# A change to a kernel

A Trainium2 kernel in raw Bass. Each change is traced through the code before it is run; then its result is given, and at the end why.

## The inputs

From the reference program:

~~~python
D_MODEL = 1024
BATCH = 1
SEQ = 512
DEPTH = 2
HEAD_DIM = 64
N_MIXERS = 4
N_HEADS_TOTAL = D_MODEL // HEAD_DIM
G = N_HEADS_TOTAL // N_MIXERS
HW = G * HEAD_DIM
MIX_WIDTH = N_MIXERS * HW
Q_BLOCK = 128
MOBA_BLOCK = 256
MOBA_TOPK = 3
MOBA_QCHUNK = 64
MLA_Q_RANK = D_MODEL // 4
MLA_KV_RANK = D_MODEL // 8
MLA_NOPE_DIM = HEAD_DIM
MLA_ROPE_DIM = HEAD_DIM // 2
MLA_V_DIM = HEAD_DIM
ROPE_THETA = 10000.0
DIL_PAIRS = ((128, 1), (512, 4), (2048, 16))
N_ALIBI_HEADS = 2 * G
D_FF = 256 * (-(-(8 * D_MODEL) // (3 * 256)))
RMS_EPS = 1e-6
NEG_INF = -1e30
MIX_SPLIT_WIDTHS = (HW, HW, HW, HW, HW, HW, G, MLA_Q_RANK, MLA_KV_RANK, MLA_ROPE_DIM, HW, HW, HW)
IN_WIDTH = sum(MIX_SPLIT_WIDTHS)
SPLIT_POINTS = tuple(int(v) for v in np.cumsum(MIX_SPLIT_WIDTHS)[:-1])
kernel_name = 'hymba_style_moba_fox_mla_dilated_macaron'
_drawn_inputs = setup_inputs
def setup_inputs(seed: int = 0) -> dict:
    key = jax.random.key(seed)
    ks = jax.random.split(key, 18)
    f32 = jnp.float32
    L, D = DEPTH, D_MODEL
    def w(k, shape, fan_in):
        return jax.random.normal(k, shape, f32) * fan_in ** -0.5
    def gain(k, shape):
        return 1.0 + 0.1 * jax.random.normal(k, shape, f32)
    return {
        'x': jax.random.normal(ks[0], (BATCH, SEQ, D), f32),
        'norm_ffn1': gain(ks[1], (L, D)),
        'ffn1_gate': w(ks[2], (L, D, D_FF), D),
        'ffn1_up': w(ks[3], (L, D, D_FF), D),
        'ffn1_down': w(ks[4], (L, D_FF, D), D_FF),
        'norm_mix': gain(ks[5], (L, D)),
        'w_in': w(ks[6], (L, D, IN_WIDTH), D),
        'forget_bias': jax.random.uniform(ks[7], (L, G), f32, 1.0, 4.0),
        'mla_q_norm': gain(ks[8], (L, MLA_Q_RANK)),
        'mla_kv_norm': gain(ks[9], (L, MLA_KV_RANK)),
        'w_uq': w(ks[10], (L, MLA_Q_RANK, G * (MLA_NOPE_DIM + MLA_ROPE_DIM)), MLA_Q_RANK),
        'w_ukv': w(ks[11], (L, MLA_KV_RANK, G * (MLA_NOPE_DIM + MLA_V_DIM)), MLA_KV_RANK),
        'w_out': w(ks[12], (L, MIX_WIDTH, D), MIX_WIDTH),
        'norm_ffn2': gain(ks[13], (L, D)),
        'ffn2_gate': w(ks[14], (L, D, D_FF), D),
        'ffn2_up': w(ks[15], (L, D, D_FF), D),
        'ffn2_down': w(ks[16], (L, D_FF, D), D_FF),
        'norm_final': gain(ks[17], (D,)),
    }
def setup_inputs(seed=0):
    import zlib
    import numpy as np
    out = dict(_drawn_inputs(seed))
    spreads = {}
    factors = {'mla_q_norm': 5.824, 'mla_kv_norm': 3.174}
    for name, (base, spread) in spreads.items():
        noise = np.random.default_rng([zlib.crc32(name.encode()), seed]).standard_normal(out[name].shape)
        drawn = base * np.exp(spread * noise) if base else spread * noise
        out[name] = __import__('jax').numpy.asarray(drawn.astype(out[name].dtype))
    for name, factor in factors.items():
        out[name] = (out[name] * factor).astype(out[name].dtype)
    return out
~~~

## The kernel

This version passes the check below. Parts that the changes do not touch are left out, as marked.

~~~python
from contextlib import ExitStack
import numpy as np
import concourse.bass as bass
from concourse import mybir
F32 = mybir.dt.float32
F32R = mybir.dt.float32r
ALU = mybir.AluOpType
ACT = mybir.ActivationFunctionType
P = 128
D = 1024
T = 512
DEPTH = 2
KD = D // P
QT = T // P
HD = 64
G = 4
HW = G * HD
FF = 256 * (-(-(8 * D) // (3 * 256)))
KF = FF // P
Q_RANK, KV_RANK, ROPE = D // 4, D // 8, HD // 2
EPS = 1e-6
# ... lines 22 to 28 stand in the diff
CKV = CQ + Q_RANK
CKR = CKV + KV_RANK
DQ = CKR + ROPE
DK, DV = DQ + HW, DQ + 2 * HW
BLK = 256
GU_STEPS = FF // BLK
DN_K = (8, 8, KF - 16)
DN_PAIRS = D // BLK
DN_STEPS = 3 * DN_PAIRS // 2
FFN_STEPS = GU_STEPS + DN_STEPS
MIX_STEPS = 8
LAYER_STEPS = 2 * FFN_STEPS + MIX_STEPS
MIX0, FFN2 = FFN_STEPS, FFN_STEPS + MIX_STEPS
MIX_HEAD_OUTS = 14
MIX_OUTS = 30
U_FFN1, U_MIX, U_LQ, U_LKV = 0, 1, 2, 3
U_VT = {"C": 4, "A": 6, "B": 10, "D": 14}
U_OT = {"C": 8, "A": 12, "B": 16, "D": 18}
U_FFN2 = 20
LAYER_USES = 21
NORMS = 5
N_FFN1, N_MIX, N_LQ, N_LKV, N_FFN2 = range(NORMS)
LAYER_X = 3 * KD
ORDER = "CABD"
ROWS = {"A": 0, "B": 2, "C": 4, "D": 6}
# ... lines 54 to 64 left out
TRI = [P * i * (i + 1) // 2 for i in range(QT + 1)]
TRT = [0, T, 2 * T, 2 * T - P]
def mix_out(s, p, o=0):
    base = {0: 0, 1: 4}.get(s, 14 + 4 * (s - 2))
# ... lines 69 to 74 stand in the diff
    return [slots[m] for slots, m in ((LATER, n - 1), (SCORED, n)) if m in slots]
def head_out(n):
    return ORDER[n // G], n % G
def raw_dmas(slot, s):
    return s + 1 + (slot == 1) * (s >= MIX0) + (s >= MIX0 + 1)
def build(nc, a, out):
    ctx = ExitStack()
    with ctx:
        def sb(name, shape, dt=F32):
            return ctx.enter_context(nc.sbuf_tensor(name, shape, dt))
        def sem(name):
            return ctx.enter_context(nc.semaphore(name))
        x = sb("x", [P, KD, T])
        xg_hi = sb("xg_hi", [P, KD, T], F32R)
# ... lines 89 to 91 left out
        lo = [sb(f"panel_lo{p}", [P, 8 * P], F32R) for p in range(4)]
        rs = sb("rs", [P, T])
        tmp = [sb(f"tmp{j}", [P, T]) for j in range(2)]
        act = [sb(f"act{j}", [P, T]) for j in range(2)]
        sel = sb("sel", [P, G, P], F32R)
        dec = sb("dec", [P, T], F32R)
        tab = [sb(f"tab{j}", [P, T]) for j in range(2)]
# ... lines 99 to 105 stand in the diff
        fbias = sb("fbias", [P, DEPTH])
        gate = sb("gate", [P, T])
        sel_col = sb("sel_col", [P, G])
        start = -(-nc.sbuf_base // 32) * 32
        sb("region", [P, 2 * KF * T])
        def at(name, offset, shape, dt=F32):
            return nc.alloc_sbuf_tensor_at(name, shape, dt, offset=start + 4 * offset)
        x_rows = at("x_rows", 0, [P, QT, D])
        y_rows = at("y_rows", 0, [P, QT, D])
        gain_rows = at("gain_rows", QT * D, [P, P])
# ... lines 116 to 122 left out
        lat_sq = at("lat_sq", 9 * T, [P, 3, T])
        lat_rs = at("lat_rs", 12 * T, [P, 2, T])
        rot = at("rot", 14 * T, [P, 2, T])
        o1 = 2 * KD * T
        q1 = at("q1", o1, [P, G, T])
        k1 = at("k1", o1 + 4 * T, [P, G, T])
# ... lines 129 to 135 left out
        o_rows = at("o_rows", o2 + 4 * TRI[QT], [P, QT, HW])
        QKV = {"C": (q1, k1, v1), "B": (q1, k1, v1), "A": (q2, k2, v2), "D": (q2, k2, v2)}
        k_misc = at("k_misc", o1 + 14 * T, [P, T])
# ... lines 139 to 145 stand in the diff
        gain_full = sem("gain_full")
        turned = sem("turned")
        raw_in = [sem(f"raw_in{r}") for r in range(2)]
        hi_ready = sem("hi_ready")
        lo_ready = sem("lo_ready")
# ... lines 151 to 153 left out
        x_ready = sem("x_ready")
        xg_hi_ready = sem("xg_hi_ready")
        xg_lo_ready = sem("xg_lo_ready")
        sq_ready = sem("sq_ready")
        sq_summed = sem("sq_summed")
        small_full = sem("small_full")
        small_free = sem("small_free")
        ln_done = sem("ln_done")
        guess = sem("guess")
        newton = sem("newton")
        rs_ready = sem("rs_ready")
# ... lines 165 to 170 left out
        lat_sq_ready = sem("lat_sq_ready")
        lat_hi_ready = sem("lat_hi_ready")
        lat_lo_ready = sem("lat_lo_ready")
        lat_summed = sem("lat_summed")
# ... lines 175 to 180 stand in the diff
        s_full = sem("s_full")
        logits_ready = sem("logits_ready")
        exp_ready = sem("exp_ready")
# ... lines 184 to 231 left out
        def each_piece(how, dst, src):
            if how[0] == "h":
                return [(dst(how)[:, k], src[:, k]) for k in range(how[1])]
# ... lines 235 to 258 stand in the diff
                    sp.dma_start(d, s).then_inc(raw_in[r], 16)
            def cols(w, l, c, n=BLK):
                tiles = w.shape[1] // P
                at_ = slice(c, c + n) if isinstance(c, int) else bass.ds(c, n)
                return w.rearrange("l (k p) n -> p (l k) n", p=P)[:, bass.ds(l * tiles, tiles), at_]
            def ffn_in(l, s0, name):
                with sp.Fori(0, GU_STEPS) as i:
                    for r, w in enumerate(("gate", "up")):
                        block_in(l, s0 + i, r, [cols(a[f"{name}_{w}"], l, i * BLK)], [rawv(r, KD, 0, BLK)])
                for b in range(3 * DN_PAIRS):
                    pair, third = b // 3, b % 3
                    src = cols(a[f"{name}_down"], l, pair * BLK)[:, 8 * third:8 * third + DN_K[third], :]
# ... lines 271 to 292 left out
            for d in range(KD):
                sp.wait_ge(y_ready, d + 1)
                sp.dma_start(out.rearrange("o (q p) d -> p (o q) d", p=P)[:, :, P * d:P * (d + 1)],
                             y_rows[:, :, P * d:P * (d + 1)]).then_inc(y_out, 16)
# ... lines 297 to 313 stand in the diff
                w_hi, w_lo = pan(hi[p], kp + k, width), pan(lo[p], kp + k, width)
                for j in range(k):
                    for t, (w, v) in enumerate(((w_hi, rhs_hi), (w_hi, rhs_lo), (w_lo, rhs_hi))):
                        mm = pe.matmul(dst, w[:, kp + j, col:col + n], v[:, k0 + j, :],
                                       start=first and j == 0 and t == 0, stop=last and j == k - 1 and t == 2)
                return mm
# ... lines 320 to 328 stand in the diff
                    pe.wait_ge(xg_lo_ready, l * LAYER_X + KD * nth + j + 1)
                    mm = products(dst, p, 1, xg_hi, xg_lo, j == 0, j == KD - 1, k0=j, kp=j)
                return mm
            def ffn(l, s0, nth, use):
                def gate_up(i, first=False):
                    for p in range(4):
# ... lines 335 to 343 left out
                        if first and p == 0:
                            pe.wait_ge(sq_summed, (l * 3 + nth + 1) * (KD - 1))
# ... lines 346 to 349 left out
                for b in range(3 * DN_PAIRS):
# ... lines 351 to 353 left out
                    for h in range(2):
                        p = 2 * (b % 2) + h
                        panel_ready(l, s0 + GU_STEPS + b // 2, p)
                        if third == 0 and pair:
                            pe.wait_ge(x_ready, l * LAYER_X + KD * (nth + 1) + 2 * pair + h - 1)
                        products(bank[4 + h][:], p, DN_K[third], a_hi, a_lo, third == 0, third == 2,
                                 k0=8 * third).then_inc(panel_used, 1)
            def project(l, m, p, ks=range(KD)):
                j = mix_out(m, p)
                b, former = out_bank(j)
                n = 2 * ROPE + G if (m, p) == (0, 3) else P
                if ks[0] == 0:
                    panel_ready(l, MIX0 + m, p)
                    if former >= 0:
                        pe.wait_ge(out_free, l * MIX_OUTS + former + 1)
                mm = products(bank[b][0:n, :], p, len(ks), xg_hi, xg_lo, ks[0] == 0, ks[-1] == KD - 1, n=n,
                              k0=ks[0], kp=ks[0])
                if ks[-1] == KD - 1:
                    mm.then_inc(panel_used, 1)
            def project_out(l, d, ks):
                p = d % 4
                if ks[0] == 0:
                    panel_ready(l, MIX0 + 6 + d // 4, p)
                    if d >= 4:
                        pe.wait_ge(x_ready, l * LAYER_X + 2 * KD + d - 3)
# ... lines 379 to 382 left out
            def up_project(l, p):
# ... lines 384 to 386 left out
                for o in range(4):
                    b, former = out_bank(mix_out(1, p, o))
                    pe.wait_ge(out_free, l * MIX_OUTS + former + 1)
                    mm = products(bank[b][:], p, k, lat_hi, lat_lo, True, True, col=P * o, width=2 * HW, k0=k0)
                    mm.then_inc(panel_used if o == 3 else up_full, 1)
# ... lines 392 to 403 stand in the diff
                q, k, _ = QKV[mixer]
                r0, rows, tile = (0, HD + ROPE, h) if mixer == "C" else (HD * (h % 2), HD, h // 2)
                e = 4 * n + i
# ... lines 407 to 411 left out
                dst = bank[S_BANK[i % 2]][:, 0:w]
# ... lines 413 to 416 left out
            def turn_probs(l, n, kts):
                for kt in kts:
                    for i in range(kt, QT):
                        dst, c = (PT_ODD, TRT[kt] - TRT[1] - P * kt) if kt % 2 else (PT_EVEN, 0)
                        last = pe.transpose(dst[:, c + P * i:c + P * (i + 1)],
                                            prob[n % 2][:, TRI[i] + P * kt:TRI[i] + P * (kt + 1)], ident[:])
                last.then_inc(pt_full, 1)
            def weigh_values(l, n):
# ... lines 425 to 428 left out
                if h == 0:
                    pe.wait_ge(small_free, l * LAYER_USES + U_VT[mixer] + 2)
                if n:
                    pe.wait_ge(o_ready, l * HEADS + n)
                for i in range(QT):
                    for kt in range(i + 1):
                        c = TRT[kt] + P * (i - kt)
                        last = pe.matmul(O_BANK[:, HD * i:HD * (i + 1)], probT[n % 2][:, c:c + P],
                                         v[:, kt, HD * h:HD * (h + 1)], start=kt == 0, stop=kt == i)
                last.then_inc(o_full, 1)
            def turn_values(l, mixer, pair):
# ... lines 440 to 445 left out
                for q in range(QT):
                    last = pe.transpose(SMALL[:, P * q:P * (q + 1)], tmp[pair][:, P * q:P * (q + 1)], ident[:])
                last.then_inc(small_full, 1)
            def turn_outputs(l, mixer, pair, dst=SMALL):
# ... lines 450 to 452 left out
                for q in range(QT):
                    last = pe.transpose(dst[:, P * q:P * (q + 1)],
                                        o_rows[:, q, P * pair:P * (pair + 1)], ident[:])
                last.then_inc(small_full, 1)
# ... lines 457 to 461 left out
            def attend(l, n):
# ... lines 463 to 469 left out
                    turn_probs(l, n - 1, [1, 3])
                if n >= 2:
                    weigh_values(l, n - 2)
# ... lines 473 to 478 stand in the diff
                first_products(l, 1, bank[0][:], 0).then_inc(panel_used, 1)
                pe.wait_ge(sq_summed, (l * 3 + 2) * (KD - 1))
                sum_squares(l, U_MIX, act[0][:])
                for p in (1, 2, 3):
# ... lines 483 to 491 stand in the diff
                project(l, 2, 0)
                for n in range(HEADS):
                    for i in range(QT):
                        if n in SCORED:
                            project(l, *SCORED[n], ks=range(2 * i, 2 * i + 2))
# ... lines 497 to 511 left out
                pe.wait_ge(small_free, l * LAYER_USES + U_OT["D"] + 2)
# ... lines 513 to 517 left out
            pe.wait_ge(sq_summed, (3 * DEPTH + 1) * (KD - 1))
            pe.wait_ge(small_free, DEPTH * LAYER_USES)
            pe.matmul(SMALL[:], ones[:], act[0][:], start=True, stop=True).then_inc(small_full, 1)
            for d in range(KD):
# ... lines 522 to 524 left out
                for q in range(QT):
                    last = pe.transpose(bank[d % 2][:, P * q:P * (q + 1)], tmp[d % 2][:, P * q:P * (q + 1)], ident[:])
                last.then_inc(z_turned, 1)
        @block.scalar
        def _(sc):
            def split_hi(l, s, p, step=None):
                step = s if step is None else step
                sc.wait_ge(panel_used, l * (4 * LAYER_STEPS) + step * 4 + p + 1)
                r = p // 2
                sc.wait_ge(raw_in[r], l * (16 * raw_dmas(r, LAYER_STEPS - 1)) + step * 16
                           + 16 * (raw_dmas(r, s) - s))
                for how, src in pieces(s, p):
                    for d, v in each_piece(how, lambda h_: place(hi[p], h_), src):
                        last = sc.activation(d, v, ACT.Copy)
                last.then_inc(hi_ready, 1)
            def x_tile(m, d, g):
                sc.wait_ge(x_ready, m * KD + d + 1)
                sc.activation(xg_hi[:, d, :], x[:, d, :], ACT.Copy, scale=gain[:, g]).then_inc(xg_hi_ready, 1)
                if d >= 3:
                    sc.wait_ge(sq_summed, m * (KD - 1) + d - 2)
# ... lines 545 to 555 stand in the diff
                        split_hi(l, following, p, step)
                        f = l * (2 * KF) + (KF if s0 else 0) + i * 2 + p % 2 + 1
                        if first and p == 0:
                            norm_guess(l, nrm)
                        if p < 2:
                            sc.wait_ge(gated, f)
                            sc.activation(tmp[p][:], tmp[p][:], ACT.Silu).then_inc(silu_ready, 1)
                        else:
                            sc.wait_ge(a_ready, f)
                            sc.activation(a_hi[:, bass.ds(i * 2 + p - 2, 1), :],
                                          act[p - 2][:].unsqueeze(1), ACT.Copy).then_inc(a_hi_ready, 1)
# ... lines 567 to 570 left out
                for b in range(3 * DN_PAIRS):
                    s = s0 + GU_STEPS + b // 2
                    for h in range(2):
                        if s + 1 < s0 + FFN_STEPS or after:
                            split_hi(l, s + 1, 2 * (b % 2) + h)
                        if b % 3 == 2:
# ... lines 577 to 583 stand in the diff
                    sc.wait_ge(o_full, l * HEADS + n - 1)
                sc.activation(probT[n % 2][:, TRT[1]:TRT[1] + T], PT_ODD[:], ACT.Copy).then_inc(pt_odd, 1)
            def outputs_hi(l, mixer, pair, src=SMALL):
                sc.wait_ge(small_full, l * LAYER_USES + U_OT[mixer] + pair + 1)
                sc.activation(mix_hi[:, ROWS[mixer] + pair, :], src[:], ACT.Copy).then_inc(mix_hi_ready, 1)
            def table_in(which, j):
                sc.dma_start(tab[j][:], a["c_tables"][which]).then_inc(tab_in[j], 16)
# ... lines 591 to 602 stand in the diff
                ffn(l, 0, 0, N_FFN1, True)
                table_in(1, 0)
                table_in(2, 1)
                for p in range(4):
                    split_hi(l, MIX0 + 1, p)
                    if p == 0:
# ... lines 609 to 618 stand in the diff
                for n in range(HEADS + 1):
                    if n < HEADS:
                        for i in range(QT):
                            sc.wait_ge(logits_ready, l * (4 * HEADS) + 4 * n + i + 1)
                            pr = prob[n % 2][:, TRI[i]:TRI[i + 1]]
                            sc.activation(pr, pr, ACT.Exp, scale=-1.0, bias=neg_max[:, n % 2, i:i + 1],
                                          accum_out=row_sum[:, n % 4, i:i + 1]).then_inc(exp_ready, 1)
# ... lines 626 to 634 left out
                    if n == 1:
                        sc.wait_ge(gate_step, l * 9 + 2)
                        g_ = gate[0:G, :]
                        sc.activation(g_, g_, ACT.Exp).then_inc(gate_exp, 1)
                        sc.wait_ge(gate_exp, l * 2 + 1)
                        sc.activation(g_, g_, ACT.Ln, bias=ones[0:G, 0:1]).then_inc(gate_exp, 1)
# ... lines 641 to 651 left out
            for d in range(KD):
                sc.wait_ge(z_turned, d + 1)
                sc.activation(y_rows[:, :, P * d:P * (d + 1)],
                              bank[d % 2][:].rearrange("p (q c) -> p q c", q=QT), ACT.Copy).then_inc(y_ready, 1)
        @block.gpsimd
        def _(po):
            def add_squares(m):
                for d in range(1, KD):
                    po.wait_ge(sq_ready, m * KD + d + 1)
                    if d > 1:
                        po.wait_ge(sq_summed, m * (KD - 1) + d - 1)
                    po.tensor_tensor(act[0][:], act[0][:], tmp[d % 2][:], ALU.add).then_inc(sq_summed, 1)
            def ffn(l, second, nth, nrm):
                with po.Fori(0, GU_STEPS) as i:
                    for j in range(2):
                        po.wait_ge(rs_ready, l * NORMS + nrm + 1)
                        po.wait_ge(silu_ready, l * (2 * KF) + (KF if second else 0) + i * 2 + j + 1)
                        po.tensor_tensor(tmp[j][:], tmp[j][:], rs[:], ALU.mult).then_inc(silu_scaled, 1)
                add_squares(l * 3 + nth + 1)
            add_squares(0)
            with po.Fori(0, DEPTH) as l:
                ffn(l, False, 0, N_FFN1)
                po.wait_ge(lat_sq_ready, l * 3 + 2)
                po.tensor_tensor(lat_sq[:, 0, :], lat_sq[:, 0, :], lat_sq[:, 1, :], ALU.add).then_inc(lat_summed, 1)
                for j in range(2):
                    po.wait_ge(out_free, l * MIX_OUTS + mix_out(1, 2, 2 + j) + 1)
                    po.wait_ge(tab_in[j], l * 80 + 16)
                    po.tensor_tensor(rot[:, j, :], rot[:, j, :], tab[j][:], ALU.mult).then_inc(rope_mul, 1)
# ... lines 680 to 682 left out
        def _(dv):
            def split_lo(l, s, p, step=None):
                step = s if step is None else step
                dv.wait_ge(hi_ready, l * (4 * LAYER_STEPS) + step * 4 + p + 1)
                for how, src in pieces(s, p):
                    for (d, v), (h_, _) in zip(each_piece(how, lambda q: place(lo[p], q), src),
                                               each_piece(how, lambda q: place(hi[p], q), src)):
                        last = dv.tensor_tensor(d, v, h_.bitcast(F32), ALU.subtract)
                last.then_inc(lo_ready, 1)
            def x_lo(nth, d, g):
                dv.wait_ge(xg_hi_ready, nth + 1)
                dv.scalar_tensor_tensor(xg_lo[:, d, :], x[:, d, :], gain[:, g], xg_hi[:, d, :].bitcast(F32),
                                        ALU.mult, ALU.subtract).then_inc(xg_lo_ready, 1)
            def x_tile(l, src, nth, d, g, half):
                dv.scalar_tensor_tensor(x[:, d, :], src[:], half, x[:, d, :], ALU.mult, ALU.add
# ... lines 698 to 716 stand in the diff
                def gate_up(i, following, step, first=False):
                    for p in range(4):
                        if first and p == 0:
                            norm(l, nrm, D, rs[:])
                        j, f = p % 2, l * (2 * KF) + (KF if s0 else 0) + i * 2 + p % 2 + 1
                        panel_done(l, s0 + i, p)
                        if p < 2:
                            dv.tensor_tensor(tmp[j][:], bank[p][:], rs[:], ALU.mult).then_inc(gated, 1)
                        else:
                            dv.wait_ge(silu_scaled, f)
                            dv.tensor_tensor(act[j][:], bank[p][:], tmp[j][:], ALU.mult).then_inc(a_ready, 1)
                        split_lo(l, following, p, step)
                        if p >= 2:
                            dv.wait_ge(a_hi_ready, f)
                            dv.tensor_tensor(a_lo[:, bass.ds(i * 2 + j, 1), :], act[j][:].unsqueeze(1),
                                             a_hi[:, bass.ds(i * 2 + j, 1), :].bitcast(F32),
                                             ALU.subtract).then_inc(a_lo_ready, 1)
# ... lines 734 to 747 left out
            def emptied(l, o, dst, src, by):
                dv.tensor_tensor(dst, src, by, ALU.mult).then_inc(out_free, 1)
            def values_turned(l, mixer, pair):
                dv.wait_ge(small_full, l * LAYER_USES + U_VT[mixer] + pair + 1)
                dv.tensor_copy(QKV[mixer][2][:, :, P * pair:P * (pair + 1)],
                               SMALL[:].rearrange("p (q c) -> p q c", q=QT)).then_inc(small_free, 1)
            def outputs_lo(l, mixer, pair, src=SMALL):
                dv.wait_ge(mix_hi_ready, l * KD + 2 * ORDER.index(mixer) + pair + 1)
                row = ROWS[mixer] + pair
                dv.tensor_tensor(mix_lo[:, row, :], src[:], mix_hi[:, row, :].bitcast(F32), ALU.subtract
                                 ).then_inc(small_free, 1)
# ... lines 759 to 763 left out
            def latents_and_rotary_key(l):
                for p in range(4):
                    if p == 0:
                        norm(l, N_MIX, D, rs[:])
                    panel_done(l, MIX0, p)
                    if p < 3:
# ... lines 770 to 776 stand in the diff
                    else:
                        n = 2 * ROPE + G
                        emptied(l, p, k_misc[0:n, :], bank[p][0:n, :], rs[0:n, :])
                        split_lo(l, MIX0 + 1, p)
                        dv.wait_ge(out_free, l * MIX_OUTS + p + 1)
                        for j in range(2):
                            dv.wait_ge(tab_in[j], l * 80 + 16)
                        dv.tensor_tensor(k_rot[0:ROPE, :], k_misc[0:ROPE, :], tab[0][0:ROPE, :], ALU.mult
                                         ).then_inc(rope_in, 1)
# ... lines 786 to 794 stand in the diff
                    for o in range(4):
                        j = mix_out(1, p, o)
                        src = bank[out_bank(j)[0]]
# ... lines 798 to 810 left out
                for h in range(G):
                    r = slice(ROPE * h, ROPE * (h + 1))
                    dv.tensor_tensor(q1[HD:HD + ROPE, h, :], rot[r, 0, :], rot[r, 1, :], ALU.add).then_inc(rope_done, 1)
            def project(l, m, p):
                panel_done(l, MIX0 + m, p)
                name = DEST[m, p]
# ... lines 817 to 844 stand in the diff
                if mixer in "AD":
                    table = tab[n % 2]
                dv.wait_ge(s_full, 4 * n + i + 1)
                w = P * (i + 1)
                dv.tensor_tensor_reduce(prob[n % 2][:, TRI[i]:TRI[i + 1]], bank[S_BANK[i % 2]][:, 0:w],
                                        table[:, T - w:T], -scale, BIG, ALU.add, ALU.min,
# ... lines 851 to 857 left out
            def outputs(l, n):
                _, h = head_out(n)
                dv.wait_ge(o_full, l * HEADS + n + 1)
                dv.reciprocal(inv_sum[:, n % 2, :], row_sum[:, n % 4, :]).then_inc(inv_ready, 1)
                dv.wait_ge(inv_ready, l * HEADS + n + 1)
                dv.tensor_tensor(o_rows[:, :, HD * h:HD * (h + 1)],
                                 O_BANK[:, 0:QT * HD].rearrange("p (q c) -> p q c", q=QT),
                                 inv_sum[:, n % 2, :].unsqueeze(2).to_broadcast([P, QT, HD]),
                                 ALU.mult).then_inc(o_ready, 1)
            dv.memset(ones[:], 1.0).then_inc(setup_done, 1)
            dv.memset(dec[:].bitcast(F32), 0.0).then_inc(setup_done, 1)
# ... lines 869 to 896 stand in the diff
                for n in range(HEADS + 1):
                    if n < HEADS:
                        for i in range(QT):
                            if i == QT - 1 and n in SCORED:
                                project(l, *SCORED[n])
# ... lines 902 to 907 left out
                    if n + 1 < HEADS and ORDER[(n + 1) // G] in "AD":
                        mixer, h = head_out(n + 1)
                        earlier = 1 + h // 2 + (2 if mixer == "D" else 0)
                        dv.wait_ge(tab_in[(n + 1) % 2], l * 80 + 16 * (earlier + 1))
                    if n:
# ... lines 913 to 922 stand in the diff
                outputs(l, HEADS - 1)
                outputs_lo(l, "D", 0)
                outputs_lo(l, "D", 1, bank[2])
                dv.sem_clear(s_full)
                for m in (6, 7):
                    for p in range(4):
                        panel_done(l, MIX0 + m, p)
                        d = 4 * (m - 6) + p
                        x_tile(l, bank[WO_BANK[p]], l * LAYER_X + 2 * KD + d, d, gain_at(l, 2, d), 1.0)
                        split_lo(l, MIX0 + m + 1, p)
                ffn(l, FFN2, 2, N_FFN2, False)
            norm(DEPTH, N_FFN1, D, rs[:])
# ... lines 935 to 941 stand in the diff
    t = np.arange(P)[:, None] + (T - P)
    dist = (t - np.arange(T)[None, :]).astype(np.int64)
    ok = dist >= 0
    f = np.float32
    out = [np.where(ok, 0.0, NEG)]
    inv = f(10000.0) ** (-np.arange(0, ROPE, 2, dtype=f) / f(ROPE))
# ... lines 948 to 961 left out
def kernel(**inputs):
# ... lines 963 to 965 left out
    sel_col = np.zeros((P, G), np.float32)
# ... lines 967 to 975 left out
~~~

## The check

Each version is built for the chip and then run in the instruction-level simulator with its race detector on. The run must end, and the outputs must be finite and agree with the reference within bounds. A version can fail by a data race, a semaphore race, a deadlock, NaN or inf, wrong values, a read of memory that it has not written, or a refusal by the build. The simulator fills memory that was never written with NaN and refuses most reads of bytes that still belong to an earlier tile.

## Change 1, to the kernel above

~~~diff
--- before.py
+++ after.py
@@ -22,7 +22,13 @@
 NEG = -1e30
 BIG = 3e38
 SCALE = HD ** -0.5
+EXP_LN = "natural_log_exp_and_others"
 SCALE_MLA = (HD + ROPE) ** -0.5
+GAINS = {"norm_ffn1": 0, "norm_final": DEPTH * KD, "norm_mix": (DEPTH + 1) * KD, "norm_ffn2": (2 * DEPTH + 1) * KD,
+         "mla_q_norm": (3 * DEPTH + 1) * KD, "mla_kv_norm": (3 * DEPTH + 1) * KD + DEPTH * Q_RANK // P}
+GAIN_ROWS = GAINS["mla_kv_norm"] + DEPTH
+X_PARTS = 2
+X_BANKS = (2, 3, 4, 5, 6)
 AQ, AK, AV, BQ, BK, BV = (HW * i for i in range(6))
 BF = 6 * HW
 CQ = BF + G
@@ -69,6 +75,9 @@
     if s == 1:
         return base + {0: 0, 1: 1, 2: 2, 3: 6}[p] + o
     return base + p
+def gain_col(l, g, d):
+    l, name = (l + 1, "norm_ffn1") if g == 3 else (l, ("norm_ffn1", "norm_mix", "norm_ffn2")[g])
+    return bass.ds(l * KD + (GAINS[name] + d), 1)
 def out_bank(j):
     return (j % 4, j - 4) if j < MIX_HEAD_OUTS else (j % 2, j - 2)
 def freed_panels(n):
@@ -99,7 +108,7 @@
         causal = sb("causal", [P, T])
         ident = sb("ident", [P, P])
         ones = sb("ones", [P, P])
-        gain = sb("gain", [P, 62])
+        gain = sb("gain", [P, GAIN_ROWS])
         neg_max = sb("neg_max", [P, 2, QT])
         row_sum = sb("row_sum", [P, 4, QT])
         inv_sum = sb("inv_sum", [P, 2, QT])
@@ -139,7 +148,13 @@
         k_rot = at("k_rot", o1 + 15 * T, [P, T])
         bank = [ctx.enter_context(nc.psum_tensor(f"bank{b}", [P, T], F32)) for b in range(8)]
         S_BANK, PT_EVEN, PT_ODD, O_BANK, SMALL = (2, 3), bank[4], bank[5], bank[6], bank[7]
+        LKV_BANK = bank[4]
         WO_BANK = (0, 1, 3, 4)
+        LAT_V = (tmp[0][:], lat_sq[:, 1, :])
+        LAT_GUESS = (tmp[1][:], lat_sq[:, 2, :])
+        gate_z = rot[0:G, 0, :]
+        gains_in = sem("gains_in")
+        gain_ready = sem("gain_ready")
         consts_in = sem("consts_in")
         x_in = sem("x_in")
         setup_done = sem("setup_done")
@@ -175,6 +190,7 @@
         rope_in = sem("rope_in")
         rope_mul = sem("rope_mul")
         rope_done = sem("rope_done")
+        rope_keys = sem("rope_keys")
         tab_in = [sem(f"tab_in{j}") for j in range(2)]
         gate_step = sem("gate_step")
         gate_exp = sem("gate_exp")
@@ -235,24 +251,10 @@
             return [(dst(how), src)]
         @block.sync
         def _(sp):
-            sp.dma_start(x_rows[:], a["x"].rearrange("o (q p) d -> p (o q) d", p=P)).then_inc(x_in, 16)
-            n_rows = 0
-            for l in range(DEPTH):
-                for g in ("norm_ffn1", "norm_mix", "norm_ffn2"):
-                    sp.dma_start(gain_rows[n_rows:n_rows + KD, :],
-                                 a[g][l].rearrange("(k p) -> k p", p=P)).then_inc(consts_in, 16)
-                    n_rows += KD
-            sp.dma_start(gain_rows[n_rows:n_rows + KD, :],
-                         a["norm_final"].rearrange("(k p) -> k p", p=P)).then_inc(consts_in, 16)
-            sp.dma_start(gain_rows[56:60, :],
-                         a["mla_q_norm"].rearrange("l (k p) -> (l k) p", p=P)).then_inc(consts_in, 16)
-            sp.dma_start(gain_rows[60:62, :], a["mla_kv_norm"]).then_inc(consts_in, 16)
-            sp.dma_start(ident[:], a["c_ident"]).then_inc(consts_in, 16)
-            sp.dma_start(sel_col[:], a["c_sel"]).then_inc(consts_in, 16)
-            sp.dma_start(causal[:], a["c_tables"][0]).then_inc(consts_in, 16)
-            with nc.allow_non_contiguous_dma(reason="eight numbers"):
-                sp.dma_start(fbias[2 * ROPE:2 * ROPE + G, :],
-                             a["forget_bias"].rearrange("l g -> g l")).then_inc(consts_in, 16)
+            for h in range(X_PARTS):
+                sp.dma_start(x_rows[:, :, h * D // X_PARTS:(h + 1) * D // X_PARTS],
+                             a["x"].rearrange("o (q p) d -> p (o q) d", p=P)[:, :, h * D // X_PARTS:(h + 1) * D // X_PARTS]
+                             ).then_inc(x_in, 16)
             def block_in(l, step, r, src, dst):
                 sp.wait_ge(lo_ready, l * (4 * LAYER_STEPS) + step * 4 + 2 * r + 2)
                 for d, s in zip(dst, src):
@@ -297,17 +299,19 @@
             sp.wait_ge(y_out, 16 * KD)
         @block.tensor
         def _(pe):
-            pe.wait_ge(consts_in, 16 * 13)
-            pe.transpose(SMALL[:, 0:62], gain_rows[0:62, :], ident[0:62, 0:62]).then_inc(gain_full, 1)
-            pe.wait_ge(x_in, 16)
+            pe.wait_ge(gains_in, 16 * (1 + len(GAINS)))
+            pe.transpose(SMALL[:, 0:GAIN_ROWS], gain_rows[0:GAIN_ROWS, :], ident[0:GAIN_ROWS, 0:GAIN_ROWS]
+                         ).then_inc(gain_full, 1)
             for d in range(KD):
-                if d >= 2:
-                    pe.wait_ge(x_ready, d - 1)
+                if d % (KD // X_PARTS) == 0:
+                    pe.wait_ge(x_in, 16 * (d // (KD // X_PARTS) + 1))
+                if d >= len(X_BANKS):
+                    pe.wait_ge(x_ready, d - len(X_BANKS) + 1)
+                    pe.wait_ge(sq_ready, d - len(X_BANKS) + 1)
                 for q in range(QT):
-                    last = pe.transpose(bank[d % 2][:, P * q:P * (q + 1)],
+                    last = pe.transpose(bank[X_BANKS[d % len(X_BANKS)]][:, P * q:P * (q + 1)],
                                         x_rows[:, q, P * d:P * (d + 1)], ident[:])
                 last.then_inc(turned, 1)
-            pe.wait_ge(setup_done, 9)
             def panel_ready(l, step, p):
                 pe.wait_ge(lo_ready, l * (4 * LAYER_STEPS) + step * 4 + p + 5)
             def products(dst, p, k, rhs_hi, rhs_lo, first, last, col=0, n=P, width=P, k0=0, kp=0):
@@ -320,9 +324,10 @@
             def small_use(l, u):
                 if u:
                     pe.wait_ge(small_free, l * LAYER_USES + u)
-            def sum_squares(l, u, src):
-                small_use(l, u)
-                pe.matmul(SMALL[:], ones[:], src, start=True, stop=True).then_inc(small_full, 1)
+            def sum_squares(l, u, src, dst=SMALL):
+                if dst is SMALL:
+                    small_use(l, u)
+                pe.matmul(dst[:], ones[:], src, start=True, stop=True).then_inc(small_full, 1)
             def first_products(l, nth, dst, p):
                 pe.wait_ge(x_ready, l * LAYER_X + KD * nth + KD - 1)
                 for j in range(KD):
@@ -392,12 +397,14 @@
             def queries_ready(l, n):
                 mixer, h = head_out(n)
                 if mixer == "C":
-                    pe.wait_ge(rope_done, l * 8 + 8)
+                    pe.wait_ge(rope_keys, l + 1)
+                    pe.wait_ge(rope_done, l * 5 + 5)
                     pe.wait_ge(out_free, l * MIX_OUTS + mix_out(1, 3, 1) + 1)
                 else:
                     keys = next(sp_ for sp_, d in DEST.items() if d == f"k{mixer}{h // 2}")
                     pe.wait_ge(out_free, l * MIX_OUTS + mix_out(*keys) + 1)
                 if n == 2 * G:
+                    pe.wait_ge(setup_done, 8)
                     pe.wait_ge(gate_step, l * 9 + 9)
             def scores(l, n, i):
                 mixer, h = head_out(n)
@@ -473,6 +480,7 @@
                 if 1 <= n <= HEADS:
                     pe.wait_ge(pt_even, l * (2 * HEADS) + 2 * (n - 1) + 1)
                     turn_probs(l, n - 1, [2])
+            pe.wait_ge(setup_done, 1)
             with pe.Fori(0, DEPTH) as l:
                 ffn(l, 0, 0, U_FFN1)
                 panel_ready(l, MIX0, 0)
@@ -483,9 +491,9 @@
                     project(l, 0, p)
                 pe.wait_ge(lat_summed, l + 1)
                 sum_squares(l, U_LQ, lat_sq[:, 0, :])
+                pe.wait_ge(lat_sq_ready, l * 3 + 3)
+                sum_squares(l, U_LKV, lat_sq[:, 2, :], LKV_BANK)
                 project(l, 1, 0)
-                pe.wait_ge(lat_sq_ready, l * 3 + 3)
-                sum_squares(l, U_LKV, lat_sq[:, 2, :])
                 project(l, 1, 1)
                 up_project(l, 2)
                 up_project(l, 3)
@@ -545,11 +553,20 @@
                 sc.activation((tmp[d % 2] if d else act[0])[:], x[:, d, :], ACT.Square).then_inc(sq_ready, 1)
             def norm_guess(l, n):
                 c = l * NORMS + n
-                use = (U_FFN1, U_MIX, U_LQ, U_LKV, U_FFN2)[n]
+                use = {N_FFN1: U_FFN1, N_MIX: U_MIX, N_FFN2: U_FFN2}[n]
+                sc.preload_act_table_set(EXP_LN)
                 sc.wait_ge(small_free, l * LAYER_USES + use + 1)
                 sc.activation(tmp[1][:], tmp[0][:], ACT.Ln).then_inc(ln_done, 1)
                 sc.wait_ge(ln_done, c + 1)
                 sc.activation(tmp[1][:], tmp[1][:], ACT.Exp, scale=-0.5).then_inc(guess, 1)
+            def latent_guesses(l):
+                for j in range(2):
+                    v, g = LAT_V[j], LAT_GUESS[j]
+                    sc.wait_ge(small_free, l * LAYER_USES + (U_LQ, U_LKV)[j] + 1)
+                    sc.activation(g[:], v[:], ACT.Ln).then_inc(ln_done, 1)
+                for j in range(2):
+                    sc.wait_ge(ln_done, l * NORMS + (N_LQ, N_LKV)[j] + 1)
+                    sc.activation(LAT_GUESS[j][:], LAT_GUESS[j][:], ACT.Exp, scale=-0.5).then_inc(guess, 1)
             def ffn(l, s0, nth, nrm, after):
                 def gate_up(i, following, step, first=False):
                     for p in range(4):
@@ -577,7 +594,7 @@
                             d = 2 * (b // 3) + h
                             x_tile(l * 3 + nth + 1, d, gain_at(l, nth + 1, d))
             def gain_at(l, g, d):
-                return bass.ds(l * (3 * KD) + g * KD + d, 1)
+                return gain_col(l, g, d)
             def copy_pt(l, n):
                 sc.wait_ge(pt_full, l * (3 * HEADS) + 3 * n + 2)
                 if n >= 2:
@@ -591,12 +608,27 @@
             def latent(l, j):
                 sc.wait_ge(out_free, l * MIX_OUTS + j + 1)
                 sc.activation(lat_sq[:, j, :], lat[:, j, :], ACT.Square).then_inc(lat_sq_ready, 1)
-                g = l * 2 + 56 + j if j < 2 else l + 60
+                g = l * 2 + (GAINS["mla_q_norm"] + j) if j < 2 else l + GAINS["mla_kv_norm"]
                 sc.activation(lat_hi[:, j, :], lat[:, j, :], ACT.Copy,
                               scale=gain[:, bass.ds(g, 1)]).then_inc(lat_hi_ready, 1)
-            sc.wait_ge(setup_done, 9)
+            sc.dma_start(ident[:], a["c_ident"]).then_inc(gains_in, 16)
+            for g, row in GAINS.items():
+                src = a[g].rearrange("(k p) -> k p", p=P) if g == "norm_final" else \
+                    a[g].rearrange("l (k p) -> (l k) p", p=P)
+                sc.dma_start(gain_rows[row:row + src.shape[0], :], src).then_inc(gains_in, 16)
+            sc.dma_start(causal[:], a["c_tables"][0]).then_inc(consts_in, 16)
+            sc.dma_start(sel_col[:], a["c_sel"]).then_inc(consts_in, 16)
+            with nc.allow_non_contiguous_dma(reason="eight numbers"):
+                sc.dma_start(fbias[2 * ROPE:2 * ROPE + G, :],
+                             a["forget_bias"].rearrange("l g -> g l")).then_inc(consts_in, 16)
+            sc.wait_ge(gain_ready, 1)
             for d in range(KD):
-                x_tile(0, d, slice(d, d + 1))
+                sc.wait_ge(turned, d + 1)
+                src = bank[X_BANKS[d % len(X_BANKS)]][:]
+                sc.activation(xg_hi[:, d, :], src, ACT.Copy, scale=gain[:, d:d + 1]).then_inc(xg_hi_ready, 1)
+                if d >= 3:
+                    sc.wait_ge(sq_summed, d - 2)
+                sc.activation((tmp[d % 2] if d else act[0])[:], src, ACT.Square).then_inc(sq_ready, 1)
             with sc.Fori(0, DEPTH) as l:
                 for p in range(4):
                     split_hi(l, 0, p)
@@ -609,10 +641,13 @@
                         norm_guess(l, N_MIX)
                     if p < 3:
                         latent(l, p)
+                sc.wait_ge(rope_done, l * 5 + 1)
+                sc.activation(k1[HD:HD + ROPE, 1:G, :],
+                              k1[HD:HD + ROPE, 0:1, :].to_broadcast([ROPE, G - 1, T]), ACT.Copy
+                              ).then_inc(rope_keys, 1)
+                latent_guesses(l)
                 split_hi(l, MIX0 + 2, 0)
-                norm_guess(l, N_LQ)
                 split_hi(l, MIX0 + 2, 1)
-                norm_guess(l, N_LKV)
                 split_hi(l, MIX0 + 2, 2)
                 split_hi(l, MIX0 + 2, 3)
                 split_hi(l, MIX0 + 3, 0)
@@ -698,19 +733,23 @@
                                         ).then_inc(x_ready, 1)
                 x_lo(nth, d, g)
             def gain_at(l, g, d):
-                return bass.ds(l * (3 * KD) + g * KD + d, 1)
-            def norm(l, n, width, dst):
-                c = l * NORMS + n
+                return gain_col(l, g, d)
+            def mean_square(l, n, width, src, v):
                 use = (U_FFN1, U_MIX, U_LQ, U_LKV, U_FFN2)[n]
                 dv.wait_ge(small_full, l * LAYER_USES + use + 1)
-                dv.tensor_scalar(tmp[0][:], SMALL[:], 1.0 / width, EPS, ALU.mult, ALU.add).then_inc(small_free, 1)
+                dv.tensor_scalar(v, src[:], 1.0 / width, EPS, ALU.mult, ALU.add).then_inc(small_free, 1)
+            def refine(l, n, v, r, dst):
+                c = l * NORMS + n
                 dv.wait_ge(guess, c + 1)
-                dv.tensor_tensor(act[1][:], tmp[1][:], tmp[1][:], ALU.mult).then_inc(newton, 1)
+                dv.tensor_tensor(act[1][:], r, r, ALU.mult).then_inc(newton, 1)
                 dv.wait_ge(newton, c * 2 + 1)
-                dv.scalar_tensor_tensor(act[1][:], act[1][:], -0.5, tmp[0][:], ALU.mult, ALU.mult).then_inc(newton, 1)
+                dv.scalar_tensor_tensor(act[1][:], act[1][:], -0.5, v, ALU.mult, ALU.mult).then_inc(newton, 1)
                 dv.wait_ge(newton, c * 2 + 2)
-                dv.scalar_tensor_tensor(dst, act[1][:], 1.5, tmp[1][:], ALU.add, ALU.mult).then_inc(rs_ready, 1)
+                dv.scalar_tensor_tensor(dst, act[1][:], 1.5, r, ALU.add, ALU.mult).then_inc(rs_ready, 1)
                 dv.wait_ge(rs_ready, c + 1)
+            def norm(l, n, width, dst):
+                mean_square(l, n, width, SMALL, tmp[0][:])
+                refine(l, n, tmp[0][:], tmp[1][:], dst)
             def panel_done(l, step, p):
                 dv.wait_ge(panel_used, l * (4 * LAYER_STEPS) + step * 4 + p + 5)
             def ffn(l, s0, nth, nrm, after):
@@ -770,7 +809,7 @@
                         emptied(l, p, lat[:, p, :], bank[p][:], rs[:])
                         split_lo(l, MIX0 + 1, p)
                         dv.wait_ge(lat_hi_ready, l * 3 + p + 1)
-                        g = l * 2 + 56 + p if p < 2 else l + 60
+                        g = l * 2 + (GAINS["mla_q_norm"] + p) if p < 2 else l + GAINS["mla_kv_norm"]
                         dv.scalar_tensor_tensor(lat_lo[:, p, :], lat[:, p, :], gain[:, bass.ds(g, 1)],
                                                 lat_hi[:, p, :].bitcast(F32), ALU.mult, ALU.subtract
                                                 ).then_inc(lat_lo_ready, 1)
@@ -786,9 +825,8 @@
                         dv.tensor_tensor(gate[0:ROPE, :], k_misc[ROPE:2 * ROPE, :], tab[1][ROPE:2 * ROPE, :], ALU.mult
                                          ).then_inc(rope_in, 1)
                         dv.wait_ge(rope_in, l * 2 + 2)
-                        for h in range(G):
-                            dv.tensor_tensor(k1[HD:HD + ROPE, h, :], k_rot[0:ROPE, :], gate[0:ROPE, :], ALU.add
-                                             ).then_inc(rope_done, 1)
+                        dv.tensor_tensor(k1[HD:HD + ROPE, 0, :], k_rot[0:ROPE, :], gate[0:ROPE, :], ALU.add
+                                         ).then_inc(rope_done, 1)
             def up_projections(l):
                 for p in (2, 3):
                     by, dst = lat_rs[:, p - 2, :], (q1, k1)[p - 2]
@@ -817,28 +855,33 @@
                 pair, (q, k, _) = int(name[2]), QKV[name[1]]
                 dst = {"q": q, "k": k}[name[0]][:, pair, :] if name[0] != "v" else tmp[pair][:]
                 emptied(l, mix_out(m, p), dst, bank[out_bank(mix_out(m, p))[0]][:], rs[:])
-            def gates_in(l):
-                dv.tensor_scalar(k_rot[0:G, :], k_misc[2 * ROPE:2 * ROPE + G, :],
-                                 fbias[2 * ROPE:2 * ROPE + G, bass.ds(l, 1)], None, ALU.add).then_inc(gate_step, 1)
-                dv.wait_ge(gate_step, l * 9 + 1)
-                dv.scalar_tensor_tensor(gate[0:G, :], k_rot[0:G, :], -1.0, k_rot[0:G, :], ALU.mult, ALU.min
-                                        ).then_inc(gate_step, 1)
-            def gates_out(l):
-                dv.wait_ge(gate_exp, l * 2 + 2)
-                dv.scalar_tensor_tensor(k_rot[0:G, :], k_rot[0:G, :], 0.0, gate[0:G, :], ALU.min, ALU.subtract
-                                        ).then_inc(gate_step, 1)
-                dv.wait_ge(gate_step, l * 9 + 3)
-                dv.tensor_tensor_scan(gate[0:G, :], ones[0:G, 0:1].to_broadcast([G, T]), k_rot[0:G, :], 0.0,
-                                      ALU.mult, ALU.add).then_inc(gate_step, 1)
-                dv.wait_ge(gate_step, l * 9 + 4)
-                dv.tensor_scalar(k_rot[0:G, :], gate[0:G, :], -1.0 / SCALE, None, ALU.mult).then_inc(gate_step, 1)
-                dv.wait_ge(gate_step, l * 9 + 5)
-                dv.tensor_copy(dec[0:G, :], k_rot[0:G, :]).then_inc(gate_step, 1)
-                dv.tensor_copy(dec[64:64 + G, :], k_rot[0:G, :]).then_inc(gate_step, 1)
-                dv.wait_ge(gate_step, l * 9 + 6)
-                for r in (32, 96):
-                    dv.tensor_tensor(dec[r:r + G, :], k_rot[0:G, :], dec[0:G, :].bitcast(F32), ALU.subtract
+            def gates(l, n):
+                z, g_ = gate_z, gate[0:G, :]
+                if n == 1:
+                    dv.tensor_scalar(z, k_misc[2 * ROPE:2 * ROPE + G, :],
+                                     fbias[2 * ROPE:2 * ROPE + G, bass.ds(l, 1)], None, ALU.add
                                      ).then_inc(gate_step, 1)
+                    dv.wait_ge(gate_step, l * 9 + 1)
+                    dv.scalar_tensor_tensor(g_, z, -1.0, z, ALU.mult, ALU.min).then_inc(gate_step, 1)
+                elif n == 2:
+                    dv.wait_ge(gate_exp, l * 2 + 2)
+                    dv.scalar_tensor_tensor(z, z, 0.0, g_, ALU.min, ALU.subtract).then_inc(gate_step, 1)
+                elif n == 3:
+                    dv.wait_ge(gate_step, l * 9 + 3)
+                    dv.tensor_tensor_scan(g_, ones[0:G, 0:1].to_broadcast([G, T]), z, 0.0, ALU.mult, ALU.add
+                                          ).then_inc(gate_step, 1)
+                elif n == 4:
+                    dv.wait_ge(gate_step, l * 9 + 4)
+                    dv.tensor_scalar(z, g_, -1.0 / SCALE, None, ALU.mult).then_inc(gate_step, 1)
+                elif n == 5:
+                    dv.wait_ge(gate_step, l * 9 + 5)
+                    dv.tensor_copy(dec[0:G, :], z).then_inc(gate_step, 1)
+                    dv.tensor_copy(dec[64:64 + G, :], z).then_inc(gate_step, 1)
+                elif n == 6:
+                    dv.wait_ge(gate_step, l * 9 + 6)
+                    for r in (32, 96):
+                        dv.tensor_tensor(dec[r:r + G, :], z, dec[0:G, :].bitcast(F32), ALU.subtract
+                                         ).then_inc(gate_step, 1)
             def logits(l, n, i):
                 mixer, h = head_out(n)
                 table, scale = causal, SCALE_MLA if mixer == "C" else SCALE
@@ -869,28 +912,35 @@
             dv.memset(sel[:].bitcast(F32), 0.0).then_inc(setup_done, 1)
             dv.memset(inv_sum[:], 0.0).then_inc(panel_used, 4)
             dv.memset(neg_max[:], 0.0).then_inc(lo_ready, 4)
-            dv.wait_ge(consts_in, 16 * 13)
-            dv.wait_ge(setup_done, 3)
+            dv.memset(row_sum[:], 0.0).then_inc(setup_done, 1)
+            dv.wait_ge(gain_full, 1)
+            dv.tensor_copy(gain[:], SMALL[:, 0:GAIN_ROWS]).then_inc(gain_ready, 1)
+            dv.wait_ge(gain_ready, 1)
+            for d in range(KD + 1):
+                if d < KD:
+                    dv.wait_ge(turned, d + 1)
+                    dv.tensor_copy(x[:, d, :], bank[X_BANKS[d % len(X_BANKS)]][:]).then_inc(x_ready, 1)
+                if d:
+                    dv.wait_ge(x_ready, d)
+                    x_lo(d - 1, d - 1, slice(d - 1, d))
+            dv.wait_ge(consts_in, 16 * 3)
+            dv.wait_ge(setup_done, 4)
             for r in range(0, P, 32):
                 dv.tensor_copy(sel[r:r + G, :, :], sel_col[r:r + G, :].unsqueeze(2).to_broadcast([G, G, P])
                                ).then_inc(setup_done, 1)
-            dv.memset(row_sum[:], 0.0).then_inc(setup_done, 1)
-            dv.wait_ge(gain_full, 1)
-            dv.tensor_copy(gain[:], SMALL[:, 0:62]).then_inc(setup_done, 1)
-            dv.wait_ge(setup_done, 9)
-            for d in range(KD):
-                dv.wait_ge(turned, d + 1)
-                dv.tensor_copy(x[:, d, :], bank[d % 2][:]).then_inc(x_ready, 1)
-                x_lo(d, d, slice(d, d + 1))
             with dv.Fori(0, DEPTH) as l:
                 for p in range(4):
                     split_lo(l, 0, p)
                 ffn(l, 0, 0, N_FFN1, True)
                 latents_and_rotary_key(l)
-                for p, (n, rank) in enumerate(((N_LQ, Q_RANK), (N_LKV, KV_RANK))):
-                    norm(l, n, rank, lat_rs[:, p, :])
-                    project(l, 1, p)
-                    split_lo(l, MIX0 + 2, p)
+                mean_square(l, N_LQ, Q_RANK, SMALL, LAT_V[0])
+                mean_square(l, N_LKV, KV_RANK, LKV_BANK, LAT_V[1])
+                project(l, 1, 0)
+                for j, n in enumerate((N_LQ, N_LKV)):
+                    refine(l, n, LAT_V[j], LAT_GUESS[j], lat_rs[:, j, :])
+                split_lo(l, MIX0 + 2, 0)
+                project(l, 1, 1)
+                split_lo(l, MIX0 + 2, 1)
                 up_projections(l)
                 project(l, 2, 0)
                 split_lo(l, MIX0 + 3, 0)
@@ -913,10 +963,7 @@
                         copy_pt(l, n - 1, 2)
                     for m, p in freed_panels(n):
                         split_lo(l, MIX0 + m + 1, p)
-                    if n == 1:
-                        gates_in(l)
-                    if n == 2:
-                        gates_out(l)
+                    gates(l, n)
                     turned_in_slot(l, n, 1)
                     if n in LATER:
                         project(l, *LATER[n])
@@ -935,7 +982,7 @@
             for d in range(KD):
                 if d >= 2:
                     dv.wait_ge(z_turned, d - 1)
-                g = 3 * DEPTH * KD + d
+                g = GAINS["norm_final"] + d
                 dv.scalar_tensor_tensor(tmp[d % 2][:], x[:, d, :], gain[:, g:g + 1], rs[:], ALU.mult, ALU.mult
                                         ).then_inc(z_ready, 1)
 def tables():
~~~

### Trace

1. Hunks in order.
- Constants: `GAINS`, `GAIN_ROWS`, `X_PARTS = 2`, five `X_BANKS`, and `gain_col`.
- Allocation: `gain` takes `GAIN_ROWS` columns. `LKV_BANK` is bank 4, `LAT_V`/`LAT_GUESS` use `tmp` and `lat_sq`, and `gate_z` is in `rot`. New semaphores are `gains_in`, `gain_ready` and `rope_keys`.
- SP: the load of `x` becomes two DMAs on `x_in`. The constant loads leave this queue.
- PE prologue: the gain transpose waits on `gains_in`, and the x transposes rotate over five banks with `x_in` waits at d=0 and d=4.
- PE later: `sum_squares` takes a bank, `queries_ready` has new counts, and the LKV sum moves ahead of `project(l, 1, 0)`.
- ACT: preload, `latent_guesses`, the constant DMAs, direct reads of the x banks, and a copy of the rotary keys.
- DVE: `norm` is split in two, one rotary key is written instead of four, `gates` is spread over n=1..6, and the prologue is reordered.

2. Gain layout. `norm_ffn1` takes rows 0..15, `norm_final` 16..23, `norm_mix` 24..39, `norm_ffn2` 40..55, `mla_q_norm` 56..59 and `mla_kv_norm` 60..61, so `GAIN_ROWS` is 62. For l=1, g=3, `gain_col` gives 2*8+d = 16+d, which is `norm_final`. For l=0, g=3 it gives 8+d, the second `norm_ffn1`. The columns are right.

3. Constant counts. `gains_in` gets 1+6 DMAs and PE waits for 112, their whole sum. `consts_in` gets three and DVE waits for 48, also the whole sum. Partial arrivals cannot meet either wait early.

4. Setup counts. The memsets of `ones`, `dec`, `sel` and `row_sum` give 1..4, and four `sel` copies give 8. PE waits for 1 before it uses `ones`, and for 8 before mixer B (n=8) uses `sel`. DVE waits for 4 before the loop, so an ACT use of `row_sum` behind `logits_ready` is covered. The ACT bias read of `ones` sits behind `gate_step`, which is later still.

5. The load of `x`. SP runs `for h in range(X_PARTS)` and issues two DMAs, each with `.then_inc(x_in, 16)`, with no wait between them. Part 0 holds columns 0..511 of each row chunk, part 1 columns 512..1023. PE at d=0 executes `pe.wait_ge(x_in, 16)`; at d=4 it waits for 32. Is 16 proof that part 0 has landed? The Trainium skill's DMA page says that a DMA raises its semaphore by one per engine as each finishes. It adds that two DMAs in flight on one semaphore can fill an earlier wait before the earlier DMA has landed. Ten increments from part 0 and six from part 1 give 16 while part of `x_rows[:, :, 0:512]` is still unwritten. Being on one queue does not order their completions. Nothing printed separates the parts: `gains_in` counts only ACT-issued DMAs. The wait for 32 is sound; the wait for 16 can be met by different increments. The suspicion stands. The original had one DMA and one wait for 16.

6. Reads of the x banks. At tile d both `sc.activation(xg_hi[:, d, :], src, ...)` and `dv.tensor_copy(x[:, d, :], bank[...])` wait only for `turned >= d+1`. For d=0 both read bank 2 over all quadrants. The skill's PSUM page says that a ScalarE read and a VectorE read of one bank and quadrant together collide on the chip. Nothing orders these two. Whether the detector counts two reads is not printed, so this is a second, less certain fault.

7. Bank reuse. At d=5 PE waits for `x_ready >= 1` and `sq_ready >= 1`, so tile 0 is drained from bank 2 by both readers. At d=7, 3 and 3 cover tile 2 in bank 4. ACT does its `xg_hi` read before the square, so `sq_ready` covers both. First FFN writes follow `xg_lo_ready` for tile 7, which needs `xg_hi_ready` 8 and thus ACT's squares of tiles 5 and 6.

8. Prologue deadlock? ACT issues its DMAs, then waits for `gain_ready`; DVE waits for `gain_full`; PE waits for `gains_in`, already issued. The chain moves. DVE copies x[d], then waits for x_ready d and runs `x_lo(d-1)`, whose `xg_hi` comes from ACT after `turned`. No cycle.

9. Latent norms. PE writes SMALL for LQ after `lat_summed`, and bank 4 for LKV after `lat_sq_ready` l*3+3. Bank 4's earlier FFN contents were read before `x_ready`. DVE drains both, writing `tmp[0]` and `lat_sq[:, 1]`; the Pool read of the latter ended before `lat_summed`. ACT's Ln into `lat_sq[:, 2]` waits for the LKV `small_free`, after the matmul read it. Guess counts are l*5+3 and l*5+4, in order. `refine` rewrites `act[1]` after the prior `rs_ready`. The next writes of bank 4 are probability transposes behind exponentials that follow DVE logits.

10. Would `project(l, 1, 0)` spoil `tmp[0]` before `refine`? Line 54 onward with `DEST` is left out. In the old order the LKV norm overwrote `tmp[0]` right after this project, so a value kept there would already be lost in passing code; the destination must be elsewhere.

11. Rotary keys. `rope_done` now rises 1+4=5 per layer. ACT waits for l*5+1, copies slot 0 to slots 1..3 on partitions 64..95, and raises `rope_keys`. PE waits for l+1 and l*5+5. Covered.

12. Gates. The counts reach 1,2 at n=1, 3 at n=2, 4, 5, then 6,7 and 8,9 at n=6. The waits 1, 3, 4, 5, 6 match, and PE's 9 is needed at n=8. `gate_z` lies in `rot`, last read by the earlier rotary adds on DVE; these raise `rope_done`, PE waits for it before the scores that raise `s_full`, and DVE's logits wait for `s_full` before the gates of n=1. That closes.

13. Forecast. The first fault met is the `x_in` wait for 16, ahead of the shared bank reads of step 6, and it exists on every schedule as an ambiguous wait. The remaining doubt is whether the detector credits same-queue DMAs with an order. A semaphore race is the forecast.

Verdict before the run: it fails with a semaphore race (chance of passing: 32 in 100).

### Result

The version failed with a semaphore race.

~~~text
SemaphoreRace: PE (I-462) waits for semaphore $103 x_in >= 16, which can be met by SP (I-78) (incremented it to 16) and also by SP (I-79) (incremented it to 32): on hardware the wait may pass after either.
~~~

## Trying a fix

Step 5 found this fault: SP's I-78 and I-79 are the two unwaited loads that raise x_in ($103) to 16 and 32, so PE's wait for 16 (I-462) may pass on mixed increments. Each part needs a semaphore of its own.

~~~diff
--- before.py
+++ after.py
@@ -157,5 +157,5 @@
         gain_ready = sem("gain_ready")
         consts_in = sem("consts_in")
-        x_in = sem("x_in")
+        x_in = [sem(f"x_in{h}") for h in range(X_PARTS)]
         setup_done = sem("setup_done")
         gain_full = sem("gain_full")
@@ -255,5 +255,5 @@
                 sp.dma_start(x_rows[:, :, h * D // X_PARTS:(h + 1) * D // X_PARTS],
                              a["x"].rearrange("o (q p) d -> p (o q) d", p=P)[:, :, h * D // X_PARTS:(h + 1) * D // X_PARTS]
-                             ).then_inc(x_in, 16)
+                             ).then_inc(x_in[h], 16)
             def block_in(l, step, r, src, dst):
                 sp.wait_ge(lo_ready, l * (4 * LAYER_STEPS) + step * 4 + 2 * r + 2)
@@ -305,5 +305,5 @@
             for d in range(KD):
                 if d % (KD // X_PARTS) == 0:
-                    pe.wait_ge(x_in, 16 * (d // (KD // X_PARTS) + 1))
+                    pe.wait_ge(x_in[d // (KD // X_PARTS)], 16)
                 if d >= len(X_BANKS):
                     pe.wait_ge(x_ready, d - len(X_BANKS) + 1)
~~~

Each semaphore now has one DMA and one wait for its whole increment: PE waits for part 0 at d=0 and for part 1 at d=4, so no other load can meet either wait. One more semaphore is allocated. The printed multi-DMA counts on gains_in and consts_in are full sums. The main risk is a second fault hidden by the first, such as the shared reads of an x bank by ACT and DVE or a slip in the reordered latent norms. Chance of passing: 82 in 100.

The patched version failed with a data race.

~~~text
PsumBankConflict: PSUM bank conflict (core 0): Activation READ(bank2) and the earlier DVE READ(bank2) both use PSUM bank 2, partitions 0-31, and nothing orders them: the earlier instruction is DVE instruction #8 and engine Activation is only synchronized with DVE instructions through #7. Two engines may not access one 2048-byte PSUM bank within the same 32-partition quadrant at the same time, reads included and whether or not their bytes overlap (here partitions 0-127 on DVE and 0-127 on Activation): the bank is one single-ported RAM per partition and the hardware does not arbitrate. On trn2 the NEFF runs to completion and NRT reports TRAINIUM_NC_ERROR_TYPE_PSUM_COLLISION (NRT_EXEC_COMPLETED_WITH_ERR, code 1004), a colliding read can return corrupted data and a colliding Activation or DVE write is mostly dropped; measured for every pairing of a PE write, an Activation read or write and a DVE read or write in one block, clean across quadrants and across banks. Order the two with a semaphore wait, or put them on different banks. (neuron-cc's scheduler fences such pairs, in a pass conco
~~~

### A second try, on top of the first

The run shows that the semaphore race is gone and that a fault it hid, the one suspected in step 6, now shows. The message, cut at its end, names Activation READ(bank2) and the earlier DVE READ(bank2), DVE instruction #8, with Activation synchronized with DVE only through #7. At d=0 `X_BANKS[0]` is bank 2: the DVE copy into `x[:, d, :]` and the ACT `xg_hi` activation both start on `turned >= 1`, and the square reads the bank too. The change's direct `src` reads on ACT set this off at all eight tiles. One repair is to order the DVE copy and both ACT reads. A wait on `x_ready >= d + 1` before ACT's first read does that; a wait on the DVE side would instead hold the copy behind ACT's squares and the Pool sums.

~~~diff
--- before.py
+++ after.py
@@ -625,4 +625,5 @@
             for d in range(KD):
                 sc.wait_ge(turned, d + 1)
+                sc.wait_ge(x_ready, d + 1)
                 src = bank[X_BANKS[d % len(X_BANKS)]][:]
                 sc.activation(xg_hi[:, d, :], src, ACT.Copy, scale=gain[:, d:d + 1]).then_inc(xg_hi_ready, 1)
~~~

The copy of tile d raises x_ready to d+1, so ACT's two reads follow it. When the bank returns at d+5, PE has waited for both x_ready and sq_ready, so the next DVE copy follows ACT's square. No cycle forms: DVE copies tile d before x_lo(d) needs xg_hi. The first FFN writes stay behind xg_lo_ready 8, and those of bank 4 behind sq_summed 7. Left-out lines and the latent reorder remain the risk. Chance of passing: 84 in 100.

The patched version passed the check.

The pass confirms that ACT's two reads of a tile, held behind `x_ready`, no longer meet DVE's copy; it was not run on a chip. Both faults are cured and ACT still reads the x banks directly. Given up is the overlap of those reads with the copy of the same tile. "The first FFN writes stay behind xg_lo_ready 8" rests on left-out lines of `gate_up`; the printed `first_products` waits for `x_ready` (7 for the first layer's first norm) and then for `xg_lo_ready` at `j + 1` before each product, so in it only the last tile's products wait for 8.

## Why change 1 failed

Two rules decide the case. The first comes from the first message: a wait that counts only some of the DMAs in flight on its semaphore can be met by the increments of a DMA that it does not count. Such an increment is safe only when it is ordered after the wait or after the increments that the wait counts, and here part 1 was ordered after neither. A wait for the whole sum, such as 32 here, has no such fault. The original kernel was protected by having one DMA on `x_in`.

The second comes from the second message and from the Trainium skill's PSUM page: two engines may not use one bank and quadrant at the same time, and two reads count. Before the change ACT's `x_tile` squared and scaled `x[:, d, :]` in SBUF behind `x_ready`, so in the prologue DVE alone read the transposed tiles from PSUM.

A chip could be harmed by both (not run). PE could transpose stale bytes of `x_rows[:, :, 0:512]`, and the colliding reads of a bank could return wrong data with an error status. Moving the constant loads between queues does not remove the second fault.

The trace in hindsight. Step 5 decided the first run: two unseparated DMAs on `x_in`, with 16 ambiguous and 32 sound. The result settles step 13's doubt: the checker does not order the increments of these two DMAs for being on one queue. Step 6 had the second fault, which the first result left unseen; the next run answered its open question, since the checker does object to two reads of one bank. The patched version keeps PE's wait on `sq_ready` from step 7, which is still needed because ACT still reads the x banks. Step 7's claim about the first FFN writes leans on left-out lines of `gate_up`, and step 10's destination is inferred because `DEST` is left out.

To carry over. When one DMA is split into parts that are waited for separately, check that no partial threshold on a shared semaphore can be filled by a later part still in flight; issue from one queue does not order their completions. When a second engine is moved to read PSUM directly, order it against every other engine's access to that bank and quadrant, reads included.
